# A change to a kernel

A Trainium2 kernel in Tile. Each change is traced through the code before it is run; then its result is given, and at the end why.

## The inputs

From the reference program:

~~~python
D_MODEL = 1024
BATCH = 1
SEQ = 256
DEPTH = 2
HEAD_DIM = 64
N_HEADS = D_MODEL // HEAD_DIM
SB_HEADS = N_HEADS // 2
NSA_HEADS = N_HEADS - SB_HEADS
NSA_KV_GROUPS = 2
FOX_HEADS = N_HEADS
CMP_LEN = 32
CMP_STRIDE = 16
SEL_LEN = 64
SEL_TOP = 16
WINDOW = 512
N_BRANCH = 3
Q_BLOCK = 128
ROPE_THETA = 500000.0
ROT_DIM = HEAD_DIM // 4
D_FF = 256 * ((8 * D_MODEL // 3 + 255) // 256)
CONV_WIDTH = 3
NORM_EPS = 1e-6
N_EVEN = (DEPTH + 1) // 2
N_ODD = DEPTH // 2
SB_W = SB_HEADS * HEAD_DIM
NSA_QW = NSA_HEADS * HEAD_DIM
NSA_KVW = NSA_KV_GROUPS * HEAD_DIM
EVEN_SPLITS = (SB_W, SB_W, SB_W, NSA_QW) + (NSA_KVW,) * 6 + (NSA_HEADS * N_BRANCH,)
EVEN_IN = sum(EVEN_SPLITS)
FOX_W = FOX_HEADS * HEAD_DIM
ODD_SPLITS = (FOX_W, FOX_W, FOX_W, FOX_HEADS)
ODD_IN = sum(ODD_SPLITS)
N_A_LAYERS = DEPTH // 2
N_B_LAYERS = DEPTH - N_A_LAYERS
D_FF_2 = 2816
A_HEADS = 8
A_KEY_DIM = 128
A_VAL_DIM = D_MODEL // A_HEADS
A_FORGET_DIM = A_HEADS * A_KEY_DIM
A_CHUNK = 64
B_GROUPS = 3
def setup_inputs(seed=0):
    out = dict(first_inputs(seed))
    for name, value in second_inputs(seed + 1).items():
        if name != "x":
            out[name + "_2"] = value
    return out
def setup_inputs(seed=0):
    import zlib
    import numpy as np
    out = dict(_drawn_inputs(seed))
    spreads = {}
    factors = {'ev_cmp_pos_k': 8.0, 'ffn_conv_b': 3.286, 'k_gain_2': 4.075, 'b_q_gain_2': 3.897}
    for name, (base, spread) in spreads.items():
        noise = np.random.default_rng([zlib.crc32(name.encode()), seed]).standard_normal(out[name].shape)
        drawn = base * np.exp(spread * noise) if base else spread * noise
        out[name] = jnp.asarray(drawn.astype(out[name].dtype))
    for name, factor in factors.items():
        out[name] = (out[name] * factor).astype(out[name].dtype)
    return out
~~~

## The kernel

This version passes the check below. Parts that the changes do not touch are left out, as marked.

~~~python
import math
from contextlib import ExitStack
import numpy as np
import concourse.bass as bass
import concourse.tile as tile
from concourse import mybir
from concourse._compat import with_exitstack
F32 = mybir.dt.float32
F32R = mybir.dt.float32r
BF16 = mybir.dt.bfloat16
U32 = mybir.dt.uint32
AF = mybir.ActivationFunctionType
ALU = mybir.AluOpType
AX = mybir.AxisListType
P = 128
T = 256
KC = 8
# ... lines 18 to 21 left out
BIG = -1e30
# ... lines 23 to 29 left out
def _constants():
# ... lines 31 to 76 left out
    sel = np.zeros((P, 16), np.float32)
# ... lines 78 to 87 left out
    off, at = {}, 0
# ... lines 89 to 101 left out
HEAD_PAD, TAIL_PAD = 384, 288 - APART
# ... lines 103 to 153 left out
PIECE_AT = {}
# ... lines 155 to 163 left out
class Net:
    def __init__(self, ctx, tc, wall, xin, consts, params, cmpw, pe, fw, rel, out, stop):
# ... lines 166 to 176 left out
        self.sp = pool("sp", 4)
        self.bp.tile([P, HEAD_PAD // 4], F32, name="pad_head")
        self.sp.tile([P, TAIL_PAD // 4], F32, name="pad_tail", bufs=1)
# ... lines 180 to 212 left out
    def psum(self, shape=(P, 512), tag="mm"):
        t = self.ps.tile([P, 512], F32, name="ps_" + tag, tag=tag, bufs=self.tags[tag])
        n = int(np.prod(shape[1:]))
        v = t[:shape[0], :n]
        if len(shape) == 3:
            v = v.rearrange("p (a b) -> p a b", a=shape[1])
        elif len(shape) == 4:
            v = v.rearrange("p (a b c) -> p a b c", a=shape[1], b=shape[2])
        return v
# ... lines 222 to 225 left out
        at, nk, nc_ = PIECE_AT[key]
# ... lines 227 to 230 left out
    def w(self, *key):
        _, nk, nc_ = PIECE_AT[key]
        n = nk * nc_
        if key == PIECES[0][0]:
            _, H, L = self.first_w
        else:
            raw, H, L = self.w_tiles()
# ... lines 238 to 244 left out
        nc.tensor.matmul(out, A[0], B[0], start=start, stop=False)
        nc.tensor.matmul(out, A[0], B[1], start=False, stop=False)
        nc.tensor.matmul(out, A[1], B[0], start=False, stop=stop)
    def gemm_a(self, out, W, j, X=None, n=P):
        XH, XL = X or (self.xH, self.xL)
# ... lines 250 to 252 left out
    def gemm(self, out, W, by_token=False, X=None, w0=0, chunks=None, cut=False):
        nc = self.nc
        X = X or (self.xH, self.xL)
        c0, c1 = chunks or (0, KC)
        k = {"skip_group_check": True}
        for c in range(c0, c1):
            for j in range(2):
                s = slice(j * P, (j + 1) * P)
                sw = slice(w0 + j * P, w0 + (j + 1) * P)
                if by_token:
                    A, B = [z[:, c, s] for z in X], [z[:, c - c0, :] for z in W]
                else:
                    A, B = [z[:, c - c0, sw] for z in W], [z[:, c, :] for z in X]
# ... lines 266 to 275 left out
    def mm(self, out, l, r, start=True, stop=True, **k):
        self.nc.tensor.matmul(out, l, r, start=start, stop=stop, **k)
    def split_x(self, m, gain, XH=None, XL=None, par=False):
        nc = self.nc
        XH, XL = (self.xH if XH is None else XH), (self.xL if XL is None else XL)
        g = gain[:, m:m + 1]
        x, H, L = self.x[:, m, :], XH[:, m, :], XL[:, m, :]
        if par:
            x = x.rearrange("p (n t) -> p t n", t=2)
            H, L = (z.rearrange("p (t n) -> p t n", t=2) for z in (H, L))
        nc.scalar.activation(H, x, AF.Copy, scale=g)
        nc.vector.scalar_tensor_tensor(L, x, g, H.bitcast(F32), op0=ALU.mult, op1=ALU.subtract)
# ... lines 288 to 316 left out
        nc.scalar.activation(dst, v, AF.Exp, scale=-0.5)
# ... lines 318 to 325 left out
        for tt in range(2):
# ... lines 327 to 363 left out
        for tt in range(2):
# ... lines 365 to 384 left out
    def ffn(self, tag, alpha, conv, done, first=None, extra=None):
        nc, tc = self.nc, self.tc
        with ExitStack() as ctx:
# ... lines 388 to 400 left out
            def project(m, n):
                o = self.psum((P, 2, T))
                W = self.w(tag, n, m)
                self.gemm(o, W, cut=(m, n) in ((2, "g"), (10, "u") if extra else None))
                return o
            def act(m, g, u):
# ... lines 407 to 411 left out
                else:
                    a = pads[(m // 2) % 3]
                    nc.vector.tensor_mul(a[:, :, 2:], g, Rb)
                    for j in range(2):
                        w3 = [cw[:, (m + j) * 3 + i:(m + j) * 3 + i + 1] for i in range(3)]
                        nc.scalar.activation(t1[:, j, :], a[:, j, 2:], AF.Identity, scale=w3[2],
                                             bias=cb[:, m + j:m + j + 1])
                        for i in (1, 0):
                            nc.vector.scalar_tensor_tensor(t1[:, j, :], a[:, j, i:i + T], w3[i], t1[:, j, :],
                                                           op0=ALU.mult, op1=ALU.add)
# ... lines 422 to 427 left out
            R = first() if first else self.norm()
            for m in range(2, NF, 2):
# ... lines 430 to 434 left out
                if extra is not None and m == 8:
                    extra(hp, R)
            for m in range(0, KC, 2):
                o = [self.psum((P, T)) for _ in range(2)]
                for k0, nk in ((0, 8), (8, 8), (16, 6)):
                    W = self.w(tag, "o", m, k0)
                    for j in range(2):
                        for c in range(nk):
                            k = k0 + c
                            s = slice(j * P, (j + 1) * P)
                            self.mm3(o[j], (W[0][:, c, s], W[1][:, c, s]), (hH[:, k, :], hL[:, k, :]),
                                     k == 0, k == NF - 1)
                for j in range(2):
# ... lines 448 to 450 left out
                    else:
                        nc.vector.scalar_tensor_tensor(x, o[j], alpha, x, op0=ALU.mult, op1=ALU.add)
                    done(m + j)
    def wout(self, tag, oH, oL, done):
        nc = self.nc
        k1 = FIRST
        for m in range(0, KC, 2):
            W = self.w(tag, "o", m)
            o = self.psum((P, 2, T))
            self.gemm(o, W, X=(oH, oL), chunks=(0, k1), cut=m == 0)
            nc.vector.tensor_add(self.x[:, m:m + 2, :], o, self.x[:, m:m + 2, :])
        for m in range(0, KC, 2):
            if m % 4 == 0:
                W = self.w(tag, "p", m)
            o = self.psum((P, 2, T))
            self.gemm(o, W, X=(oH, oL), w0=m % 4 * P, chunks=(k1, KC))
            nc.vector.tensor_add(self.x[:, m:m + 2, :], o, self.x[:, m:m + 2, :])
# ... lines 468 to 481 stand in the diff
        Pt = self.ap.tile([P, n * 384], F32, name=f"Pt{n}")
        A = lambda i: Pt[:, i * 256:(i + 1) * 256]
# ... lines 484 to 492 stand in the diff
            nc.vector.tensor_reduce(nm[:], mx[:], AX.X, ALU.max, negate=True)
            if scale != 1.0:
                nc.vector.tensor_scalar(nm[:], nm[:], scale, None, ALU.mult)
            for h, (a, b) in ((1, (0, n * 256)), (0, (n * 256, n * 384))):
                nc.scalar.activation(Pt[:, a:b], Pt[:, a:b], AF.Exp, bias=nm[:, h:h + 1], scale=scale,
                                     accum_out=sums[:, h])
        else:
            nm = self.sp.tile([P, 2, n], F32, name=f"nm{n}")
            nc.vector.tensor_scalar(nm[:], mx[:], -scale, None, ALU.mult)
            for i in range(n):
                for h, v in ((1, A(i)), (0, B(i))):
                    nc.scalar.activation(v, v, AF.Exp, bias=nm[:, h, i:i + 1], scale=scale,
                                         accum_out=sums[:, h, i:i + 1])
        return [(A(i), B(i)) for i in range(n)]
    def transpose_p(self, AB):
        nc = self.nc
        A, B = AB
        pp = self.psum((P, 384), "PT")
        for i, s in enumerate((A[:, 128:256], B, A[:, 0:128])):
            nc.tensor.transpose(pp[:, i * P:(i + 1) * P], s, self.ident[:])
        PT = self.ap.tile([P, 384], F32, name="PT", bufs=self.npt)
        nc.scalar.copy(PT[:], pp)
# ... lines 515 to 531 stand in the diff
        for tt in range(2):
            nc.tensor.transpose(p[:, tt * P:(tt + 1) * P], on[:, tt], self.ident[:])
        if rev:
            H, L = (z.rearrange("p (n t) -> p t n", t=2)[:, :, ::-1] for z in (H, L))
            p = p.rearrange("p (t n) -> p t n", t=2)
        nc.scalar.copy(H, p)
        nc.vector.tensor_sub(L, p, H.bitcast(F32))
    def even(self, done):
        nc, tc = self.nc, self.tc
        with ExitStack() as ctx:
            self.banks(ctx, mm=3, S=2, PT=2, o=1)
            cp = ctx.enter_context(tc.tile_pool(name="e_c", bufs=1))
            self.ap = ap = ctx.enter_context(tc.tile_pool(name="e_a", bufs=2))
            oH = cp.tile([P, KC, T], F32R, name="oH")
            oL = cp.tile([P, KC, T], F32R, name="oL")
            Rn = R = None
            K = {}
            def consts():
                for n in ("utri", "cmask", "cos", "sin", "rot", "cmpadd", "cmpone"):
# ... lines 551 to 564 left out
                K["esel"] = self.const("esel", cp, rows=32)
            SB = {}
# ... lines 567 to 571 left out
            def rope(dst, src, cs, sn, n):
                r = self.psum((P, n), "PT")
                self.mm(r, K["rot"][:], src)
                t = ap.tile([P, 512], F32, name="rp_t", tag="kT")
                if n == 512:
                    v = lambda z: z.rearrange("p (a b) -> p a b", a=2)
                    c2, s2 = (z[:, None, :].to_broadcast([P, 2, T]) for z in (cs, sn))
# ... lines 579 to 586 left out
            def project(*key):
                o = self.psum((P, 2, T))
                W = self.w("ev", *key)
# ... lines 590 to 616 left out
            def compress(kv):
                Y = cp.tile([P, 2, 2, T], F32, name="kx")
# ... lines 619 to 626 left out
            def compress2(Y):
# ... lines 628 to 640 left out
                for g in range(2):
                    nc.scalar.copy(kcn[64 * g:64 * g + 64, :], pk[:, 16 * g:16 * g + 15])
                kc = cp.tile([P, 15], F32, name="kcr")
                rope(kc[:], kcn[:], K["cos"][:, 31::16], K["sin"][:, 31::16], 15)
                vt = self.psum((P, 2, 64), "PT")
                for a in range(2):
                    self.mm(vt[:, a, :], K["esel"][:32, a * P:(a + 1) * P], kcs[1][:])
                vcz = cp.tile([P, P], F32, name="vcz")
                nc.scalar.copy(vcz[:], vt.rearrange("p a b -> p (a b)"))
                return kc, vcz
            def compressed(qr, kc, gview):
                Sc = [self.psum((P, 2, 4, 32), "S") for _ in range(2)]
                for j in range(4):
                    for tt in range(2):
                        for a in range(2):
                            rows = slice(64 * a, 64 * a + 64)
                            self.mm(Sc[a][:, tt, j, 0:15], qr[j // 2][rows, j % 2, tt * P:(tt + 1) * P], kc[rows, :])
# ... lines 658 to 661 left out
                bc = lambda z, tt: z[:, tt, None, :].to_broadcast([P, 8, 15])
                cm = cp.tile([P, 16], F32, name="cm")
                cja = ce[:].rearrange("p t (j a) c -> p t j a c", a=2)
                for tt in range(2):
                    for a in range(2):
                        nc.vector.scalar_tensor_tensor(cja[:, tt, :, a], Sc[a][:, tt, :, 0:15], 0.125,
                                                       bc(cv(K["cmpadd"]), tt)[:, 0:4], op0=ALU.mult, op1=ALU.add)
                cef = ce[:].rearrange("p t h c -> p (t h) c")
                nc.vector.tensor_reduce(cm[:], cef, AX.X, ALU.max)
                nc.vector.tensor_sub(cef, cef, cm[:, :, None].to_broadcast([P, 16, 15]))
                nc.scalar.activation(cef, cef, AF.Exp)
                for tt in range(2):
                    nc.vector.tensor_mul(ce[:, tt], ce[:, tt], bc(cv(K["cmpone"]), tt))
                nc.vector.tensor_reduce(cm[:], cef, AX.X, ALU.add)
                nc.vector.tensor_scalar(cm[:], cm[:], 1e-30, None, ALU.max)
                cr = cp.tile([P, 2, 4, 2], F32, name="cr")
                nc.vector.reciprocal(cr[:], cm[:].rearrange("p (t j a) -> p t j a", t=2, j=4))
                nc.vector.tensor_mul(cr[:], cr[:], gview[:, :, :, 0].rearrange("p t (a j) -> p t j a", a=2))
                for tt in range(2):
                    nc.vector.tensor_mul(Pc[:, tt, :, 0:15], ce[:, tt],
                                         cr[:, tt].rearrange("p j a -> p (j a)")[:, :, None].to_broadcast([P, 8, 15]))
                PcT = cp.tile([P, 2, T], F32, name="PcT")
                pc = self.psum((P, 2, T), "PT")
# ... lines 685 to 688 left out
                nc.scalar.copy(PcT[:], pc)
                return PcT
            NS, NO = {}, {}
            def weigh(j, b):
                rows = [slice(64 * a, 64 * a + 64) for a in range(2)]
                Sl = self.scores([qr[j // 2][r, j % 2, :] for r in rows], [kkr[r, b, :] for r in rows])
                sm = self.sp.tile([P, 2, 2], F32, name="sm2")
                ABs = self.softmax(Sl, [K["cmask"], K["cmask"]], 0.125, sm)
# ... lines 697 to 724 stand in the diff
                nc.vector.scalar_tensor_tensor(qT[:], SB.pop(("q", u)) if u == 0 else project("sq", u), 0.125, Rb,
                                               op0=ALU.mult, op1=ALU.mult)
                SB["q", u] = qT
            def sb_k(u):
                kT = ap.tile([P, 2, T], F32, name="kT")
                Rb = R[:, None, :].to_broadcast([P, 2, T])
                nc.vector.tensor_mul(kT[:], SB.pop(("k", u)) if u == 0 else project("sk", u), Rb)
                SB["k", u] = kT
            def sb_v(u):
                vN = ap.tile([P, 2, T], F32, name="vN")
                natural(SB.pop(("v", u)) if u == 0 else project("sv", u), vN)
                SB["v", u] = vN
            def first():
                for n in "qkv":
                    SB[n, 0] = project("s" + n, 0)
# ... lines 740 to 743 left out
            def stick_a(u, j, a):
                smb, idb = K["smb"], K["idb"]
                qT, kT = SB["q", u], SB["k", u]
                rows = slice(64 * a, 64 * a + 64)
                Z = self.psum((P, 512), "S")
                self.mm(Z[:, 128:384], idb[:], smb[:], stop=False, skip_group_check=True)
                self.mm(Z[:, 256:384], kT[rows, j, 0:128], qT[rows, j, 0:128], start=False, stop=True,
                        skip_group_check=True)
                self.mm(Z[:, 384:512], kT[rows, j, 0:128], qT[rows, j, 128:256], start=False, skip_group_check=True)
                self.mm(Z[:, 128:256], kT[rows, j, 128:256], qT[rows, j, 128:256], start=False, stop=True,
                        skip_group_check=True)
                Zv = Z[:, 128:512]
                sp = ap.tile([P, 384], F32, name="sb_sp", tag="PT", bufs=4)
                t = ap.tile([P, 384], F32, name="sb_t", tag="Pt2")
                nc.scalar.activation(t[:], Zv, AF.Abs)
                nc.scalar.activation(t[:], t[:], AF.Exp, scale=-1.0)
                nc.scalar.activation(t[:], t[:], AF.Ln, bias=1.0)
                nc.vector.scalar_tensor_tensor(sp[:], Zv, 0.0, t[:], op0=ALU.max, op1=ALU.add)
# ... lines 762 to 786 stand in the diff
                n, w = it[0], [int(z) for z in it[1:]]
                if n == "i":
                    first()
                elif n in "qkv":
                    (sb_q, sb_k, sb_v)["qkv".index(n)](*w)
                elif n == "a":
                    stick_a(*w)
                elif n == "b":
                    stick_b(*w)
                elif n == "G":
# ... lines 797 to 799 left out
                elif n == "D":
                    kc, vcz = compress2(E["Y"])
                elif n == "K":
                    kkr = roped(project("ks"), "kkr")
                elif n == "V":
                    vs = cp.tile([P, 2, T], F32, name="vs")
                    natural(project("vs"), vs)
                elif n == "Q":
                    qr[w[0]] = roped(project("nq", w[0]), f"nqr{w[0]}")
                elif n == "P":
                    PcT = compressed(qr, kc, gview)
                elif n == "x":
                    weigh(*w)
                elif n == "y":
                    mix(*w)
            self.wout("ev", oH, oL, done)
    def fox(self, done):
        nc, tc = self.nc, self.tc
        with ExitStack() as ctx:
            self.banks(ctx, mm=3, S=2, PT=2, o=1)
            cp = ctx.enter_context(tc.tile_pool(name="x_c", bufs=1))
            self.ap = ap = ctx.enter_context(tc.tile_pool(name="x_a", bufs=2))
            oH = cp.tile([P, KC, T], F32R, name="oH")
            oL = cp.tile([P, KC, T], F32R, name="oL")
            cmask = self.const("cmask", cp)
            self_ = self.const("sel", cp)
            sel = cp.tile([P, 16], F32R, name="selr")
            nc.scalar.copy(sel[:], self_[:])
# ... lines 828 to 834 left out
            CF = cp.tile([P, T], F32R, name="CF")
            def project(n, u):
                o = self.psum((P, 2, T))
                W = self.w("fx", n, u)
                self.gemm(o, W, n == "v")
                return o
            def forget(f, R):
# ... lines 842 to 845 left out
                nc.vector.tensor_scalar(fs[:], fs[:], self.p("bf"), None, ALU.add)
                nc.scalar.activation(ft[:], fs[:], AF.Abs)
                nc.scalar.activation(ft[:], ft[:], AF.Exp, scale=-1.0)
                nc.scalar.activation(ft[:], ft[:], AF.Ln, bias=1.0)
                nc.vector.tensor_scalar(fs[:], fs[:], 0.0, None, ALU.min)
                nc.vector.tensor_sub(ft[:], ft[:], fs[:])
                nc.vector.tensor_tensor_scan(cum[:], self.ones[:].to_broadcast([P, T]), ft[:], 0.0, ALU.mult, ALU.add)
                nc.scalar.copy(CF[:], cum[:])
                for i in (32, 96):
                    nc.vector.tensor_sub(CF[i:i + 32, :], cum[i:i + 32, :], CF[i:i + 32, :].bitcast(F32))
            def weigh(u, j, qT, kT, e):
# ... lines 857 to 874 stand in the diff
                nc.vector.tensor_mul(qT[:], q, Rb)
            def key(u, k):
                B["k", u] = kT = ap.tile([P, 2, T], F32, name="kT")
                nc.vector.tensor_mul(kT[:], k, Rb)
            for it in FXD.split():
                n, w = it[0], [int(z) for z in it[1:]]
                if n == "a":
                    q, k = project("q", 0), project("k", 0)
                    f = self.psum((P, T), "S")
                    self.gemm_a(f, (fH[:], fL[:]), 0)
                    R = self.norm(150)
                    B["pv"] = project("v", 0)
                    Rn = self.by_token(R)
                    Rb = R[:, None, :].to_broadcast([P, 2, T])
# ... lines 889 to 895 left out
                elif n == "v":
                    B["v", w[0]] = vN = ap.tile([P, 2, T], F32, name="vN")
                    v = project("v", w[0]) if w[0] else B["pv"]
                    for tt in range(2):
                        nc.scalar.activation(vN[:, tt, :], v[:, tt, :], AF.Copy, scale=Rn[:, tt:tt + 1])
                elif n == "w":
                    B["e", w[0], w[1]] = e = []
                    weigh(*w, B["q", w[0]], B["k", w[0]], e)
                else:
                    mix(*w, B["v", w[0]], B.pop(("e", w[0], w[1])))
            self.wout("fx", oH, oL, done)
    def hgrn(self, done):
        nc, tc = self.nc, self.tc
        with ExitStack() as ctx:
            self.banks(ctx, mm=4, S=2, PT=1, o=1)
            cp = ctx.enter_context(tc.tile_pool(name="r_c", bufs=1))
            self.ap = ap = ctx.enter_context(tc.tile_pool(name="r_a", bufs=2))
            oH = cp.tile([P, KC, T], F32R, name="oH")
            oL = cp.tile([P, KC, T], F32R, name="oL")
# ... lines 915 to 919 left out
            for i in range(4):
                s = cp.tile([P, 3, P], F32, name=f"ST{i}")
                nc.gpsimd.memset(s[:], 0.0)
                STs.append(s)
# ... lines 924 to 937 left out
            def project(n, u):
                o = self.psum((P, 2, T))
                W = self.w("hg", n, u)
# ... lines 941 to 977 left out
            def out(u, a, ST, vN, m4, onat):
# ... lines 979 to 983 left out
                on = ap.tile([P, 2, P], F32, name="on", bufs=2)
                nc.scalar.copy(on[:], o)
                for tt in range(2):
                    sq = ap.tile([P, P], F32, name="osq", bufs=1)
                    nc.scalar.activation(sq[:], on[:, tt, :], AF.Square,
                                         accum_out=m4[:, 2 * a + tt:2 * a + tt + 1])
                onat.append(on)
            def gate(u, m4, onat, hg):
                rr = self.sp.tile([P, 4], F32, name="hr")
# ... lines 993 to 1000 left out
                of = ap.tile([P, 2, T], F32, name="of", bufs=1)
# ... lines 1002 to 1005 left out
            B = {}
# ... lines 1007 to 1016 left out
            def forget(u, pf):
# ... lines 1018 to 1030 left out
                X = ap.tile([P, 8, 2 * T], F32, name="X")
                x4 = lambda z: z.rearrange("p (b i) -> p b i", i=4)
                cm = x4(cf)[:, :, 1]
                G = ap.tile([P, 6, 2 * T // 4], F32, name="G", bufs=1)
# ... lines 1035 to 1046 left out
            def query(u, pq):
                X = B["X", u]
# ... lines 1049 to 1052 left out
            for it in HGD.split():
# ... lines 1054 to 1076 left out
                elif n == "o":
                    if w[1] == 0:
                        B["m", u], B["on", u] = self.sp.tile([P, 4], F32, name="hm"), []
# ... lines 1080 to 1083 left out
    def dilated(self, kH, kL, Rkv, done):
        nc, tc = self.nc, self.tc
        with ExitStack() as ctx:
# ... lines 1087 to 1089 left out
            gp = ctx.enter_context(tc.tile_pool(name="d_g", bufs=3))
            oH = cp.tile([P, KC, T], F32R, name="oH")
            oL = cp.tile([P, KC, T], F32R, name="oL")
            RM = cp.tile([P, 2, 2], F32, name="RM")
            RS = cp.tile([P, 2, 2], F32, name="RS")
            def project(u, g, n, cut):
                o = self.psum((P, 2, T))
                W = self.w("dl", n, u, g)
                self.gemm(o, W, True, None if n == "q" else (kH, kL), cut=cut)
                return o
            def scales():
                Rn = self.norm(80, tokens=True)
                for i, r in enumerate((Rn, Rkv)):
                    nc.vector.tensor_mul(RM[:, i], r[:], r[:])
                    nc.vector.tensor_scalar(RS[:, i], r[:], 0.125 if i == 0 else 1.0, None, ALU.mult)
                nc.vector.tensor_scalar(RM[:], RM[:], 1.0 / 64, None, ALU.mult)
            def head_norm(q, k):
                ss = self.sp.tile([P, 2, 2, 4], F32, name="ss")
                rs = self.sp.tile([P, 2, 2, 4], F32, name="rsh")
                raw = []
                for i, o in enumerate((q, k)):
                    r = ap.tile([P, 2, T], F32, name=f"qk{i}")
                    nc.scalar.copy(r[:], o)
                    raw.append(r)
                    sq = ap.tile([P, 2, T], F32, name="sqh", bufs=1)
                    nc.scalar.activation(sq[:], r[:], AF.Square)
                    nc.vector.tensor_reduce(ss[:, i].rearrange("p a b -> p (a b)"),
                                            sq[:].rearrange("p t (h d) -> p (t h) d", d=64), AX.X, ALU.add)
                ssf = ss[:].rearrange("p i t h -> p (i t) h")
                rsf = rs[:].rearrange("p i t h -> p (i t) h")
                nc.vector.tensor_mul(ssf, ssf, RM[:].rearrange("p i t -> p (i t)")[:, :, None].to_broadcast([P, 4, 4]))
                nc.vector.tensor_scalar(ssf, ssf, EPS, None, ALU.add)
                self.rsqrt_tiny(rsf, ssf, (4, 4))
                nc.vector.tensor_mul(rsf, rsf, RS[:].rearrange("p i t -> p (i t)")[:, :, None].to_broadcast([P, 4, 4]))
                for i, r in enumerate(raw):
                    v = r[:].rearrange("p t (h d) -> p (t h) d", d=64)
                    nc.vector.tensor_mul(v, v, rs[:, i].rearrange("p t h -> p (t h)")[:, :, None].to_broadcast([P, 8, 64]))
                return raw
            def turn(raw, g):
                out = []
                for i, (r, gn) in enumerate(zip(raw, ("qg", "kg"))):
                    dst = gp.tile([P, 2, T], F32, name="qkT"[i::2], bufs=3)
                    tp = self.psum((P, 2, 2, P), "PT")
# ... lines 1133 to 1138 left out
                    out.append(dst)
                return out
            def values(v):
                vN = gp.tile([P, 2, T], F32, name="vN", bufs=3)
                for tt in range(2):
                    nc.scalar.activation(vN[:, tt, :], v[:, tt, :], AF.Copy, scale=Rkv[:, tt:tt + 1])
                return vN
            def biases(u):
                b0 = gp.tile([P, 4, 258], F32, name="bt0", bufs=1)
                b1 = gp.tile([P, 4, 2, P], F32, name="bt1", bufs=1)
                src = lambda o, ap_: bass.AP(tensor=self.scr.tensor, offset=self.scr.offset + 4 * u * 512 + o, ap=ap_)
                for i in range(2):
# ... lines 1151 to 1188 stand in the diff
                n, w = it[0], tuple(int(z) for z in it[1:])
                cut = heads and its[min(i + 1, len(its) - 1)][0] in "qkvns"
                heads = n in "wmt" or heads and n in "ns"
                if n == "q" or n == "k":
                    B[(n,) + w] = project(*w, n, cut)
                    if it[2:] == "0" and n == "k":
                        B["b", w[0]] = biases(w[0])
                elif n == "v":
                    B[("v",) + w] = values(project(*w, n, cut))
                elif n == "s":
                    scales()
                elif n == "n":
                    B[("r",) + w] = head_norm(B.pop(("q",) + w), B.pop(("k",) + w))
                elif n == "t":
# ... lines 1203 to 1219 stand in the diff
        dp = self.ctx.enter_context(tc.tile_pool(name="scr", bufs=1, space=bass.MemoryType.DRAM))
        scr = dp.tile([2, 16, 512], F32, name="scr")
        self.scr = scr[:]
        hot = self.const("hot", cp, rows=33)
        rel = cp.tile([33, 48], F32, name="rel")
        nc.vector.memset(rel[:], 1.0)
        nc.scalar.dma_start(rel[:32, :], self.rel)
        for i in range(2):
            pb = self.psum((16, 512), self.small)
            for c, w, g in (((0, 512, 0),), ((0, 256, 1), (256, 256, 2)))[i]:
                self.mm(pb[:, c:c + w], rel[:, 16 * g:16 * g + 16], hot[:33, 512 * i + c:512 * i + c + w])
# ... lines 1231 to 1235 left out
    def run(self):
# ... lines 1237 to 1240 left out
        self.first_w = raw, H, L = self.w_tiles()
        n, src = 2048, self.w_src(PIECES[0][0])
        NQ, nk = 4, 2
        for i in range(NQ):
            s = slice(i * n // NQ, (i + 1) * n // NQ)
            nc.sync.dma_start(self.x[:, nk * i:nk * i + nk, :], xv[:, nk * i:nk * i + nk, :])
            nc.sync.dma_start(raw[:, s], src[:, s])
        for i in range(NQ):
            s = slice(i * n // NQ, (i + 1) * n // NQ)
            for m in range(nk * i, nk * i + nk):
                self.split_x(m, self.p("an0"))
            self.w_split(raw, H, L, s)
# ... lines 1253 to 1264 left out
        def first():
# ... lines 1266 to 1271 left out
            t = self.sp.tile([P, T], F32, name="r12", bufs=1)
# ... lines 1273 to 1316 left out
def _lay(i):
# ... lines 1318 to 1326 left out
    rows = np.concatenate([np.arange(512)] + [512 + h * 64 + np.arange(64) for j in range(4) for h in (j, j + 4)])
    mats["ev_w_out"] = mats["ev_w_out"][rows]
    wall = np.empty(W_SIZE, f)
    for name, src, k0, nk, cols in PIECES:
        at, _, w = PIECE_AT[name]
# ... lines 1332 to 1372 left out
def build(arrays, stop=None):
# ... lines 1374 to 1376 left out
    for name, a in arrays.items():
        args.append(nc.dram_tensor(f"in_{name}_dram", a.shape, mybir.dt.from_np(a.dtype), kind="ExternalInput").ap())
    args.append(nc.dram_tensor("out_0_dram", (P, KC, T), F32, kind="ExternalOutput").ap())
# ... lines 1380 to 1389 left out
~~~

## The check

Each version is built for the chip and then run in the instruction-level simulator with its race detector on. The run must end, and the outputs must be finite and agree with the reference within bounds. A version can fail by a data race, a semaphore race, a deadlock, NaN or inf, wrong values, a read of memory that it has not written, or a refusal by the build. The simulator fills memory that was never written with NaN and refuses most reads of bytes that still belong to an earlier tile. Tile gives a tile its slot at its first write; tiles of one tag take their slots in the order in which the code first writes them, while other ready work may be reordered; a deadlock over slots is found when the kernel is built. The race detector takes semaphore waits and drains, with what follows from them, as order. Queue order serves between TensorE's matmuls and transposes, except in the row-tile case below; on another engine it does not order a compute instruction's write after an earlier compute instruction's read, whatever the distance. It also counts as data races, when nothing orders them, two engines on one PSUM bank and 32-partition quadrant, reads included; two matmuls from different row tiles of one tiling mode into one bank and quadrant; and two Pool instructions in which different Q7 cores both read or both write the same 16 partitions, the cores being counted from each operand's start partition. A wait on an engine's compute instruction covers its earlier compute instructions. Most reads of SBUF or PSUM bytes last written under another tensor's name are refused, padding included.

## Change 1, to the kernel above

~~~diff
--- before.py
+++ after.py
@@ -468,14 +468,17 @@
             for j in range(2):
                 done(m + j)
     def scores(self, q, k, extra=None):
-        S = [self.psum((P, 384), "S") for _ in range(2)]
-        for c, n, t in ((0, 256, slice(128, 256)), (256, 128, slice(0, 128))):
+        S = []
+        for n, t in ((256, slice(128, 256)), (128, slice(0, 128))):
+            o = self.psum((P, 2, n), "S")
             for a in range(2):
-                self.mm(S[a][:, c:c + n], q[a][:, t], k[a][:, 0:n], stop=extra is None)
+                self.mm(o[:, a], q[a][:, t], k[a][:, 0:n], start=a == 0, stop=extra is None and a == 1,
+                        skip_group_check=True)
             for a in range(2):
                 if extra is not None:
-                    extra(a, S[a][:, c:c + n], n)
-        return S
+                    extra(a, o[:, a], n)
+            S.append(o)
+        return [(S[0][:, a], S[1][:, a]) for a in range(2)]
     def softmax(self, Sl, masks, scale, sums, joint=False):
         nc = self.nc
         n = len(Sl)
@@ -484,9 +487,9 @@
         B = lambda i: Pt[:, n * 256 + i * 128:n * 256 + (i + 1) * 128]
         mx = self.sp.tile([P, 2, n], F32, name=f"mx{n}")
         for i in range(n):
-            nc.vector.tensor_tensor_reduce(A(i), Sl[i][:, 0:256], masks[i][:, 0:256], 1.0, 2 * BIG,
+            nc.vector.tensor_tensor_reduce(A(i), Sl[i][0], masks[i][:, 0:256], 1.0, 2 * BIG,
                                            ALU.add, ALU.max, mx[:, 1, i:i + 1])
-            nc.vector.tensor_tensor_reduce(B(i), Sl[i][:, 256:384], masks[i][:, 128:256], 1.0, 2 * BIG,
+            nc.vector.tensor_tensor_reduce(B(i), Sl[i][1], masks[i][:, 128:256], 1.0, 2 * BIG,
                                            ALU.add, ALU.max, mx[:, 0, i:i + 1])
         if joint:
             nm = self.sp.tile([P, 2], F32, name="nmj")
@@ -515,17 +518,21 @@
         return PT
     def pv(self, o, v0, v1, PT, first):
         k = {"skip_group_check": True}
-        self.mm(o[:, 1], PT[:, 256:384], v0, start=first, stop=False, **k)
-        self.mm(o[:, 1], PT[:, 0:128], v1, start=False, **k)
-        self.mm(o[:, 0], PT[:, 128:256], v0, start=False, **k)
-    def scale_out(self, o, sm, H, L, rev=False):
-        nc = self.nc
-        rs = self.sp.tile([P, 2, 2], F32, name="rs2")
-        nc.vector.reciprocal(rs[:], sm[:])
-        on = self.ap.tile([P, 2, P], F32, name="on")
-        v = lambda z: z.rearrange("p t (a d) -> p (t a) d", d=64)
-        nc.vector.tensor_mul(v(on[:]), v(o), rs[:].rearrange("p t a -> p (t a)")[:, :, None].to_broadcast([P, 4, 64]))
-        self.heads_out(on, H, L, rev)
+        for v, t, c in ((v0, slice(0, 256), slice(128, 384)), (v1, slice(128, 256), slice(0, 128))):
+            for a in range(2):
+                self.mm(o[64 * a:64 * a + 64, t], v[a], PT[a][:, c], start=first and v is v0, stop=False, **k)
+    def scaled(self, ABs, rs):
+        for a, AB in enumerate(ABs):
+            for tt in range(2):
+                v = AB[1 - tt]
+                self.nc.vector.tensor_scalar(v, v, rs[:, tt, a:a + 1], None, ALU.mult)
+    def pair_out(self, p, H, L, rev=False):
+        nc = self.nc
+        if rev:
+            H, L = (z.rearrange("p (n t) -> p t n", t=2)[:, :, ::-1] for z in (H, L))
+            p = p.rearrange("p (t n) -> p t n", t=2)
+        nc.scalar.copy(H, p)
+        nc.vector.tensor_sub(L, p, H.bitcast(F32))
     def heads_out(self, on, H, L, rev=False):
         nc = self.nc
         p = self.psum((P, T), "PT")
@@ -697,28 +704,20 @@
                 rs = self.sp.tile([P, 2, 2], F32, name="rs2")
                 nc.vector.reciprocal(rs[:], sm[:])
                 nc.vector.tensor_mul(rs[:], rs[:], gview[:, :, j::4, 1 + b])
-                for a in range(2):
-                    for tt in range(2):
-                        v = ABs[a][1 - tt]
-                        nc.vector.tensor_scalar(v, v, rs[:, tt, a:a + 1], None, ALU.mult)
+                self.scaled(ABs, rs)
                 NS[j, b] = ABs
             def mix(j, b):
                 if b == 0:
-                    NO[0] = self.psum((P, 2, P), "o")
+                    NO[0] = self.psum((P, T), "o")
                 o, ABs = NO[0], NS.pop((j, b))
-                for a in range(2):
-                    PT = self.transpose_p(ABs[a])
-                    s = slice(128 * b + 64 * a, 128 * b + 64 * a + 64)
-                    self.pv(o[:, :, 64 * a:64 * a + 64], vs[:, 0, s], vs[:, 1, s], PT, a + b == 0)
+                PT = [self.transpose_p(AB) for AB in ABs]
+                v0, v1 = ([vs[:, i, 128 * b + 64 * a:128 * b + 64 * a + 64] for a in range(2)] for i in range(2))
+                self.pv(o, v0, v1, PT, b == 0)
                 if b == 0:
                     return
                 rr = slice(64 * (j % 2), 64 * (j % 2) + 64)
-                for tt in range(2):
-                    self.mm(o[:, tt], PcT[rr, j // 2, tt * P:(tt + 1) * P], vcz[rr, :], start=False,
-                            skip_group_check=True)
-                on = ap.tile([P, 2, P], F32, name="on")
-                nc.scalar.copy(on[:], o)
-                self.heads_out(on, oH[:, 4 + j, :], oL[:, 4 + j, :])
+                self.mm(o, vcz[rr, :], PcT[rr, j // 2, :], start=False, skip_group_check=True)
+                self.pair_out(o, oH[:, 4 + j, :], oL[:, 4 + j, :])
             def sb_q(u):
                 qT = ap.tile([P, 2, T], F32, name="qT")
                 Rb = R[:, None, :].to_broadcast([P, 2, T])
@@ -762,25 +761,21 @@
                 SB["z", u, j, a] = Z, sp
             def stick_b(u, j, a):
                 utri, nones = K["utri"], K["nones"]
-                if a == 0:
-                    NO[0] = self.psum((P, 2, P), "o")
-                o = NO[0]
                 Z, sp = SB.pop(("z", u, j, a))
                 Zv = Z[:, 128:512]
                 vN = SB["v", u]
                 self.mm(Z[:, 256:512], utri[:], sp[:, 128:384], start=False, stop=True, skip_group_check=True)
                 self.mm(Z[:, 384:512], nones[:], sp[:, 0:128], start=False, stop=True, skip_group_check=True)
                 self.mm(Z[:, 128:256], utri[:], sp[:, 0:128], start=False, stop=True, skip_group_check=True)
-                aT = ap.tile([P, 384], F32, name="PT", bufs=4)
+                aT = SB["p", a] = ap.tile([P, 384], F32, name="PT", bufs=4)
                 nc.scalar.activation(aT[:], Zv, AF.Exp)
-                h = slice((2 * j + a) * 64, (2 * j + a) * 64 + 64)
-                self.pv(o[:, :, 64 * a:64 * a + 64], vN[:, 0, h], vN[:, 1, h], aT, a == 0)
                 if a == 0:
                     return
+                o = self.psum((P, T), "o")
+                h = [slice((2 * j + i) * 64, (2 * j + i) * 64 + 64) for i in range(2)]
+                self.pv(o, *([vN[:, t, x] for x in h] for t in range(2)), [SB["p", i] for i in range(2)], True)
                 c = 2 * u + j
-                on = ap.tile([P, 2, P], F32, name="on")
-                nc.scalar.copy(on[:], o)
-                self.heads_out(on, oH[:, c, :], oL[:, c, :])
+                self.pair_out(o, oH[:, c, :], oL[:, c, :])
             E = {}
             qr = [None, None]
             for it in EVD.split():
@@ -857,18 +852,20 @@
                 rows = [slice(64 * a, 64 * a + 64) for a in range(2)]
                 def extra(a, S, n):
                     h = 4 * u + 2 * j + a
-                    self.mm(S, sel[rows[a], h:h + 1].to_broadcast([64, P]), CF[rows[a], 0:n], start=False)
+                    self.mm(S, sel[rows[a], h:h + 1].to_broadcast([64, P]), CF[rows[a], 0:n], start=False, stop=a == 1,
+                            skip_group_check=True)
                 Sl = self.scores([qT[r, j, :] for r in rows], [kT[r, j, :] for r in rows], extra)
                 sm = self.sp.tile([P, 2, 2], F32, name="sm2")
-                e[:] = [self.softmax(Sl, [cmask, cmask], 0.125, sm), sm]
+                e[:] = self.softmax(Sl, [cmask, cmask], 0.125, sm)
+                rs = self.sp.tile([P, 2, 2], F32, name="rs2")
+                nc.vector.reciprocal(rs[:], sm[:])
+                self.scaled(e, rs)
             def mix(u, j, vN, e):
-                ABs, sm = e
-                o = self.psum((P, 2, P), "o")
-                for a in range(2):
-                    PT = self.transpose_p(ABs[a])
-                    s = slice((2 * j + a) * 64, (2 * j + a) * 64 + 64)
-                    self.pv(o[:, :, 64 * a:64 * a + 64], vN[:, 0, s], vN[:, 1, s], PT, a == 0)
-                self.scale_out(o, sm, oH[:, 2 * u + j, :], oL[:, 2 * u + j, :])
+                o = self.psum((P, T), "o")
+                PT = [self.transpose_p(AB) for AB in e]
+                s = [slice((2 * j + a) * 64, (2 * j + a) * 64 + 64) for a in range(2)]
+                self.pv(o, *([vN[:, t, x] for x in s] for t in range(2)), PT, True)
+                self.pair_out(o, oH[:, 2 * u + j, :], oL[:, 2 * u + j, :])
             B = {}
             def query(u, q):
                 B["q", u] = qT = ap.tile([P, 2, T], F32, name="qT")
@@ -1151,38 +1148,44 @@
                     nc.scalar.dma_start(b0[:, :, 129 * i:129 * i + 129], src(256 * (1 - i), [[1, P], [512, 4], [1, 129]]))
                 nc.scalar.dma_start(b1[:].rearrange("p h g n -> p (h g) n"), src(16 * 512, [[1, P], [256, 8], [1, P]]))
                 return b0, b1
-            def weigh(u, G, bias, j, t, sm):
+            def weigh(u, G, bias, j, t):
                 two = lambda z: z.rearrange("p (b n) -> p b n", b=2)
-                S = [self.psum((P, 512), "S") for _ in range(2)]
-                for g, c, n in ((0, 0, 256), (1, 256, P), (2, 384, P)):
+                S = [self.psum((P, 2, 256), "S") for _ in range(2)]
+                for g, i, c in ((0, 0, slice(0, 256)), (1, 1, slice(0, P)), (2, 1, slice(P, 256))):
                     for a in range(2):
-                        q, k = (G[g][i][64 * a:64 * a + 64, j, :] for i in range(2))
-                        self.mm(S[a][:, c:c + n], q[:, t * P:t * P + P], k if g == 0 else k[:, t * P:t * P + P])
+                        q, k = (G[g][z][64 * a:64 * a + 64, j, :] for z in range(2))
+                        self.mm(S[i][:, a, c], q[:, t * P:t * P + P], k if g == 0 else k[:, t * P:t * P + P],
+                                start=g < 2 and a == 0, stop=g != 1 and a == 1, skip_group_check=True)
                 Pt = ap.tile([P, 2, 512], F32, name="Pt")
                 mx = self.sp.tile([P, 2, 2], F32, name="mx")
-                for a in range(2):
-                    b0, b1 = bias[0][:, 2 * j + a, :], bias[1][:, 2 * j + a]
-                    m0 = two(b0[:, 1:257])[:, ::-1] if t == 0 else two(b0[:, 0:258])[:, :, 0:P]
-                    for i, m in enumerate((m0, b1)):
-                        c = slice(256 * i, 256 * i + 256)
-                        nc.vector.tensor_tensor_reduce(two(Pt[:, a, c]), two(S[a][:, c]), m, 1.0, 2 * BIG, ALU.add,
-                                                       ALU.max, mx[:, a, i:i + 1])
+                m0 = [two(b[:, 1:257])[:, ::-1] if t == 0 else two(b[:, 0:258])[:, :, 0:P]
+                      for b in (bias[0][:, 2 * j + a, :] for a in range(2))]
+                for i, m in enumerate((m0, [bias[1][:, 2 * j + a] for a in range(2)])):
+                    for a in range(2):
+                        nc.vector.tensor_tensor_reduce(two(Pt[:, a, 256 * i:256 * i + 256]), two(S[i][:, a]), m[a], 1.0,
+                                                       2 * BIG, ALU.add, ALU.max, mx[:, a, i:i + 1])
                 nm = self.sp.tile([P, 2], F32, name="nmj")
                 nc.vector.tensor_reduce(nm[:], mx[:], AX.X, ALU.max, negate=True)
+                sm, rs = (self.sp.tile([P, 2], F32, name=n) for n in ("smj", "rsj"))
                 for a in range(2):
-                    nc.scalar.activation(Pt[:, a], Pt[:, a], AF.Exp, bias=nm[:, a:a + 1], accum_out=sm[:, t, a:a + 1])
+                    nc.scalar.activation(Pt[:, a], Pt[:, a], AF.Exp, bias=nm[:, a:a + 1], accum_out=sm[:, a:a + 1])
+                nc.vector.reciprocal(rs[:], sm[:])
+                for a in range(2):
+                    nc.vector.tensor_scalar(Pt[:, a], Pt[:, a], rs[:, a:a + 1], None, ALU.mult)
                 return Pt
             def mix(v, Pt, j, t, o):
+                PTs = []
                 for a in range(2):
-                    s = slice((2 * j + a) * 64, (2 * j + a) * 64 + 64)
                     pp = self.psum((P, 4, P), "PT")
                     for i in range(4):
                         nc.tensor.transpose(pp[:, i], Pt[:, a, i * P:(i + 1) * P], self.ident[:])
                     PT = ap.tile([P, 4, P], F32, name="PT", bufs=3)
                     nc.scalar.copy(PT[:], pp)
-                    for i, val in enumerate((v[0][:, 0, s], v[0][:, 1, s], v[1][:, t, s], v[2][:, t, s])):
-                        self.mm(o[:, t, 64 * a:64 * a + 64], PT[:, i], val, start=a + t + i == 0, stop=False,
-                                skip_group_check=True)
+                    PTs.append(PT)
+                for i, val in enumerate((v[0][:, 0], v[0][:, 1], v[1][:, t], v[2][:, t])):
+                    for a in range(2):
+                        self.mm(o[64 * a:64 * a + 64, t * P:t * P + P], val[:, (2 * j + a) * 64:(2 * j + a) * 64 + 64],
+                                PTs[a][:, i], start=t + i == 0, stop=False, skip_group_check=True)
             B = {}
             its, heads = DLD.split(), True
             for i, it in enumerate(its):
@@ -1203,17 +1206,15 @@
                     B[("T",) + w] = turn(B.pop(("r",) + w), w[1])
                 elif n == "w":
                     u, jj, t = w
-                    if t == 0:
-                        B["m", u, jj] = self.sp.tile([P, 2, 2], F32, name="sm2")
                     G = [B["T", u, g] for g in range(3)]
-                    B[("p",) + w] = weigh(u, G, B["b", u], jj, t, B["m", u, jj])
+                    B[("p",) + w] = weigh(u, G, B["b", u], jj, t)
                 else:
                     u, jj, t = w
                     if t == 0:
-                        o = self.psum((P, 2, P), "o")
+                        o = self.psum((P, T), "o")
                     mix([B["v", u, g] for g in range(3)], B.pop(("p",) + w), jj, t, o)
                     if t == 1:
-                        self.scale_out(o, B["m", u, jj], oH[:, 2 * u + jj, :], oL[:, 2 * u + jj, :], rev=True)
+                        self.pair_out(o, oH[:, 2 * u + jj, :], oL[:, 2 * u + jj, :], rev=True)
             self.wout("dl", oH, oL, done)
     def bias_scratch(self, cp, R=None):
         nc, tc = self.nc, self.tc
~~~

### Trace

1. The hunks, in order.
- `scores`: the two "S" PSUM tiles are now split by query block, shapes `(P, 2, 256)` and `(P, 2, 128)`, with head `a` on the middle axis; flags `start=a == 0`.
- `softmax`: reads `Sl[i][0]`, `Sl[i][1]`.
- `pv`: operands swapped, output `o[64*a:64*a+64, t]`; new `scaled` and `pair_out`; `scale_out` removed.
- `even.weigh`/`mix`: `scaled`; "o" tile `(P, T)`; both PT tiles live; one compressed matmul.
- `stick_b`: `aT` kept in `SB["p", a]`; `pv` once at `a == 1`.
- `fox.weigh`/`mix`: `extra` flags; new `rs2`; normalisation before the transpose.
- `dilated.weigh`/`mix`/driver: "S" tiles `(P, 2, 256)` split by group; new `smj`, `rsj`; transposed output.

2. Which bank does each score matmul write? `psum` allocates `[P, 512]` F32, 2 KiB per partition, one whole bank. Before the change, `S[a]` was one tile per head: head 0 wrote one bank, head 1 the other. Now, first trip, `n=256`: `o = self.psum((P, 2, 256), "S")`; `o[:, 0]` is columns 0:256 and `o[:, 1]` columns 256:512 of the same bank. Last trip, `n=128`: columns 0:128 and 128:256 of the second bank. The stationary operand `q[a][:, t]` has 128 columns, so each matmul writes all 128 partitions, all four quadrants.

3. Which part of the array does each use? In `even.weigh`: `rows = [slice(64 * a, 64 * a + 64) ...]`, `qr[j // 2][r, j % 2, :]`, `kkr[r, b, :]`. For `a=0` both operands start at partition 0, K=64; for `a=1` both start at partition 64, K=64. The Trainium skill, "TensorE: Matmul & The Clock Gate", states that the row of the tile position follows the start partition of `lhsT` and `rhs`, and that matmuls in distinct row groups run concurrently, starting a few nanoseconds apart. The two matmuls are thus row tiles 0 and 64 of one tiling mode (64 rows, 128 columns).

4. Does anything order them? The loop is `for a in range(2): self.mm(o[:, a], q[a][:, t], k[a][:, 0:n], start=a == 0, ...)`, two TensorE instructions traced back to back into one tile. `mm` is a bare `nc.tensor.matmul`; `skip_group_check` is a flag on accumulation groups and carries no wait. Tile gives two TensorE instructions queue order only, and the check does not accept queue order across row tiles. The Trainium skill, "PSUM — Partial Sum Buffer", states that different row tiles may not access one bank at the same time, that software must synchronise them, and that two such writes into one bank and quadrant raise the collision error. Could a wait arise by accident? A wait that orders them would have to follow from the completion of the `a=0` matmul. The `a=1` matmul waits on the producers of `qr[...]` and `kkr`, written before either matmul, and on the slot, already given at the `a=0` write. No reader of `o[:, 0]` lies between: `softmax` is called after `scores` returns. The pair is unordered, on one bank and all four quadrants: a data race by the check's rule, on every call of `scores`.

5. The same pattern elsewhere. `fox.weigh` passes `qT[r, j, :]`, `kT[r, j, :]` and adds `extra`, with `sel[rows[a], ...]` and `CF[rows[a], 0:n]`: the bank receives row tiles 0, 64, 0, 64 in turn. `dilated.weigh`: `g=0` writes `S[0][:, 0, 0:256]` and `S[0][:, 1, 0:256]` from partitions 0:64 and 64:128; `g=1` and `g=2` put four such matmuls into `S[1]`. The untouched `compressed` shows the separation that was dropped: `Sc[a]` is one bank per row tile.

6. Are the written-bits right in the scores? `a=0` with `start=True` clears the bank's bits on all quadrants and sets columns 0:n; `a=1` without start finds n:2n clear and overwrites; `extra` finds both set and adds. In `dilated`, `start=g < 2 and a == 0`: `g=1, a=0` clears `S[1]` and writes 0:128; `g=1, a=1` writes 256:384, `g=2` writes 128:256 and 384:512, each on clear bits. Taken in program order, the values come out as before.

7. New `pv`. `transpose_p` lays PT out as [keys 128:256 × queries 128:256 | keys 0:128 × queries 0:128 | keys 0:128 × queries 128:256]. First trip: `v0[a]` (K=128, M=64) against `PT[a][:, 128:384]` gives queries 0:256. Second: `v1[a]` against `PT[a][:, 0:128]` adds into queries 128:256. K is 128, so these are column tiles: `a=0` writes quadrants 0–1, `a=1` quadrants 2–3, and each `start` clears only its own quadrants. `v is v0` is true on the first trip only, the lists being distinct objects. Disjoint quadrants, correct sums.

8. The compressed matmul `self.mm(o, vcz[rr, :], PcT[rr, j // 2, :], start=False)`: K=64, M=128, N=256, the transpose of the old pair. All 128×256 bits were set by `pv` at `b == 0`, so it adds. It is one row tile among full-row matmuls, a different tiling mode, which the check's rule does not cover; the next use of the "o" slot waits on `pair_out`.

9. `pair_out` reads PSUM on ScalarE (`scalar.copy(H, p)`) and VectorE (`tensor_sub(L, p, H.bitcast(F32))`). The second reads `H`, so it waits for the first, and it has one PSUM input only.

10. Slots. `mix` now holds two "PT" SBUF tiles at once. In `even` the tag shows `bufs=4` and in `dilated` `bufs=3`; the PSUM "PT" tiles are freed by the copy. `self.npt` for `fox` is set in lines left out. In `stick_b`, `sp` and `aT` share tag "PT" and `aT` of `a=0` lives until `a=1`; with two "S" banks, two `sp` and two `aT` make four against `bufs=4`. The order strings `EVD`, `FXD`, `DLD` are left out, so no slot cycle follows from the printed lines.

11. New names. `rs2` in `fox` is written by `reciprocal` from `sm`, filled by `accum_out` for both `h` and both `i`; `rs[:, tt, a]` meets `AB[1 - tt]`, so `tt=1` scales A, matching `h=1`. `smj` is written per `a` before `reciprocal`. They add some bytes to `sp`; the SBUF total cannot be formed, `TAIL_PAD` and the pool sizes resting on omitted lines.

12. Weighing. Values, bits and shapes hold in steps 6 to 11. A build refusal over space or slots would come earlier but is not shown by any printed line. The fault of step 4 is certain on every schedule: two row tiles write one bank and quadrant with queue order alone, first in `even.weigh` or whichever `scores` call runs first, again in `fox` and `dilated`. The version is expected to fail with a data race, a PSUM bank conflict.

Verdict before the run: it fails with a data race (chance of passing: 5 in 100).

### Result

The version failed with a data race.

~~~text
PsumBankConflict: PSUM bank conflict (core 0): PE WRITE(ps_S_1106) and the earlier PE WRITE(ps_S_1106) both use PSUM bank 5, partitions 0-31, and nothing orders them: the earlier instruction is PE instruction #650 and engine PE is only synchronized with PE instructions through #637. PSUM collision: two Tensor Engine matmuls from different row tiles (stationary operands at SBUF partitions 0 and 64, tiling mode 64x128) write the same PSUM bank quadrant (partitions 0-127 and 0-127) without ordering. The PE array runs different row tiles of one tiling mode concurrently; on trn2 this is NRT error 1004 (PSUM_COLLISION) at 4 or more fp32 columns per matmul and silently wrong sums at 1-2 columns.
Prior Instruction I-1107 :  PE Matmult wait:S[DVE_49]>=121 out=[dt.float32@ps_S_1106_set:[[512, 128], [1, 256]]] in=[dt.float32@kkr_714_set:[[512, 64], [1, 256]], dt.float32@nqr0_928_set+128:[[512, 64], [1, 128]]] start_tensor_calc=True stop_tensor_calc=False tile_size=(64, 128) tile_position=(0, 0) 
Current Instruction I-1108 :  PE Matmult out=[dt.float32@ps_S_1106_set+256:[[512, 128], [1, 256]]] in=[dt.float32@kkr_714_set+32768:[[512, 64], [1, 256]], dt.float32@nqr0_928_set+32896:[[512, 64], [1, 128]]] start_tensor_calc=False stop_tensor_calc=True tile_size=(64, 128) tile_position=(64, 0)  update:S[PE_49]+=2
~~~

## Trying a fix

Step 4 found it: I-1107 and I-1108 in `even.weigh` are row tiles (0, 0) and (64, 0), both into `ps_S_1106`, bank 5, synchronized only through #637. Step 5 names `extra` and `dilated.weigh`. One bank per head must return there; two "S" banks suffice.

~~~diff
--- before.py
+++ after.py
@@ -469,15 +469,12 @@
                 done(m + j)
     def scores(self, q, k, extra=None):
-        S = []
-        for n, t in ((256, slice(128, 256)), (128, slice(0, 128))):
-            o = self.psum((P, 2, n), "S")
+        S = [self.psum((P, 384), "S") for _ in range(2)]
+        for c, n, t in ((0, 256, slice(128, 256)), (256, 128, slice(0, 128))):
             for a in range(2):
-                self.mm(o[:, a], q[a][:, t], k[a][:, 0:n], start=a == 0, stop=extra is None and a == 1,
-                        skip_group_check=True)
+                self.mm(S[a][:, c:c + n], q[a][:, t], k[a][:, 0:n], stop=extra is None)
             for a in range(2):
                 if extra is not None:
-                    extra(a, o[:, a], n)
-            S.append(o)
-        return [(S[0][:, a], S[1][:, a]) for a in range(2)]
+                    extra(a, S[a][:, c:c + n], n)
+        return [(z[:, 0:256], z[:, 256:384]) for z in S]
     def softmax(self, Sl, masks, scale, sums, joint=False):
         nc = self.nc
@@ -853,6 +850,5 @@
                 def extra(a, S, n):
                     h = 4 * u + 2 * j + a
-                    self.mm(S, sel[rows[a], h:h + 1].to_broadcast([64, P]), CF[rows[a], 0:n], start=False, stop=a == 1,
-                            skip_group_check=True)
+                    self.mm(S, sel[rows[a], h:h + 1].to_broadcast([64, P]), CF[rows[a], 0:n], start=False)
                 Sl = self.scores([qT[r, j, :] for r in rows], [kT[r, j, :] for r in rows], extra)
                 sm = self.sp.tile([P, 2, 2], F32, name="sm2")
@@ -1155,6 +1151,5 @@
                     for a in range(2):
                         q, k = (G[g][z][64 * a:64 * a + 64, j, :] for z in range(2))
-                        self.mm(S[i][:, a, c], q[:, t * P:t * P + P], k if g == 0 else k[:, t * P:t * P + P],
-                                start=g < 2 and a == 0, stop=g != 1 and a == 1, skip_group_check=True)
+                        self.mm(S[a][:, i, c], q[:, t * P:t * P + P], k if g == 0 else k[:, t * P:t * P + P])
                 Pt = ap.tile([P, 2, 512], F32, name="Pt")
                 mx = self.sp.tile([P, 2, 2], F32, name="mx")
@@ -1163,5 +1158,5 @@
                 for i, m in enumerate((m0, [bias[1][:, 2 * j + a] for a in range(2)])):
                     for a in range(2):
-                        nc.vector.tensor_tensor_reduce(two(Pt[:, a, 256 * i:256 * i + 256]), two(S[i][:, a]), m[a], 1.0,
+                        nc.vector.tensor_tensor_reduce(two(Pt[:, a, 256 * i:256 * i + 256]), two(S[a][:, i]), m[a], 1.0,
                                                        2 * BIG, ALU.add, ALU.max, mx[:, a, i:i + 1])
                 nm = self.sp.tile([P, 2], F32, name="nmj")
~~~

Each "S" bank now receives one row tile only, 0 or 64, in `scores`, `extra` and `dilated.weigh`; the matmul flags return to those of the passing kernel. The transposed `pv`, `scaled` and `pair_out` stay. They have not yet run to the end, so a slot deadlock over "PT" or a space refusal could still show, but the build got through and their written-bits hold in step 7, which makes a pass likely. Chance of passing: 82 in 100.

The patched version passed the check.

The run confirms that one bank per head row tile in `scores`, `extra` and `dilated.weigh` cures the fault; it was not run on a chip. No hunk was tested alone. The patch gives up the grouping of "S" tiles by query block or group, but keeps the transposed `pv`, `scaled` and `pair_out`. In `dilated.weigh` the `i` loop stays outermost, so `S[0]` is now read by the first and third reductions. The try gave a wrong reason for its doubt: a slot deadlock or a space refusal shows at the build, not for want of a run to the end. What the stopped run had left open included the values and the races of the code after the conflict.

## Why change 1 failed

The rule: different row tiles of one tiling mode run concurrently and may not write one bank and quadrant unsynchronised. The message states it, and the Trainium skill, "PSUM — Partial Sum Buffer", agrees: error 1004 from 4 fp32 columns per matmul. These matmuls have 256, so the error is to be expected on a chip too (not run). Before the change, `S[a]` protected them: two live tiles, one bank per row tile.

The trace in hindsight. Steps 2 to 4 decided it. A detail of steps 1 and 11 is false: `rs2` is no new name in `sp`, since `scale_out` already used it there for `fox`, as `even.weigh` did; of the three only `smj` and `rsj` add bytes. The repeats that step 5 named in `fox` and `dilated` were not reported by the failing run; the patched version has neither. Step 10 rested on left-out lines (`self.npt`, the order strings), and its count of four "PT" tiles was a guess at the schedule; step 11 could not form the SBUF total. The failing run got past the build, which settles the doubts over space and slots for that version, and the pass settles them for the patched one. The patched version keeps the code of steps 7 to 9, which settles those for the simulator only.

To carry over. When a change regroups matmul outputs among PSUM tiles, list for each bank the start partitions of the operands of the matmuls that write it. Two matmuls from different row tiles of one tiling mode, such as K=64 from partitions 0 and 64 here, may not write one bank and quadrant without a wait or an explicit drain between them; otherwise they need separate banks or quadrants; disjoint columns and queue order do not suffice.
